# A change to a kernel

A Trainium2 kernel in raw Bass. Each change is traced through the code before it is run; then its result is given, and at the end why.

## The inputs

From the reference program:

~~~python
D_MODEL = 1024
BATCH = 1
SEQ = 512
DEPTH = 2
GRID_W = 64
CTX_LEN = 256
HEAD_DIM = 64
N_HEADS = D_MODEL // HEAD_DIM
A_HEADS = 3 * N_HEADS // 8
A_KV = 2
B_HEADS = N_HEADS // 4
C_HEADS = N_HEADS - A_HEADS - B_HEADS
C_KV = 2
MIX_WIDTH = N_HEADS * HEAD_DIM
WINDOW = 128
A_BLOCK = 128
NA_KH = 8
NA_KW = 16
NA_QCOLS = 16
NA_SLAB = NA_QCOLS + NA_KW
C_BLOCK = 128
FFN_HIDDEN = ((8 * D_MODEL + 3 * 256 - 1) // (3 * 256)) * 256
ROPE_THETA = 10000.0
EPS = 1e-6
NEG_INF = -1e30
_IN_WIDTHS = (A_HEADS * HEAD_DIM, A_KV * HEAD_DIM, A_KV * HEAD_DIM,
              B_HEADS * HEAD_DIM, B_HEADS * HEAD_DIM, B_HEADS * HEAD_DIM,
              C_HEADS * HEAD_DIM, C_KV * HEAD_DIM, C_KV * HEAD_DIM)
IN_WIDTH = sum(_IN_WIDTHS)
IN_SPLIT_POINTS = tuple(int(v) for v in np.cumsum(_IN_WIDTHS)[:-1])
kernel_name = 'hymba_style_diffusion_hybrid_block'
_drawn_inputs = setup_inputs
def setup_inputs(seed: int = 0) -> dict:
    key = jax.random.key(seed)
    ks = jax.random.split(key, 17)
    f32 = jnp.float32
    def nrm(k, shape, s):
        return jax.random.normal(k, shape, f32) * s
    return {
        'x': nrm(ks[0], (BATCH, SEQ, D_MODEL), 1.0),
        'c': nrm(ks[1], (BATCH, D_MODEL), 1.0),
        'ctx': nrm(ks[2], (BATCH, CTX_LEN, D_MODEL), 1.0),
        'c_ctx': nrm(ks[3], (D_MODEL,), 1.0),
        'w_mod': nrm(ks[4], (DEPTH, D_MODEL, 6 * D_MODEL), 0.5 * D_MODEL ** -0.5),
        'b_mod': nrm(ks[5], (DEPTH, 6 * D_MODEL), 0.01),
        'norm_attn': 1.0 + nrm(ks[6], (DEPTH, D_MODEL), 0.01),
        'norm_ffn': 1.0 + nrm(ks[7], (DEPTH, D_MODEL), 0.01),
        'w_in': nrm(ks[8], (DEPTH, D_MODEL, IN_WIDTH), D_MODEL ** -0.5),
        'qk_norm': 1.0 + nrm(ks[9], (DEPTH, 6, HEAD_DIM), 0.01),
        'sink': nrm(ks[10], (DEPTH, A_HEADS), 0.5),
        'rpb': nrm(ks[11], (DEPTH, B_HEADS, 2 * NA_KH - 1, 2 * NA_KW - 1), 0.1),
        'w_out': nrm(ks[12], (DEPTH, MIX_WIDTH, D_MODEL), MIX_WIDTH ** -0.5),
        'w_gate': nrm(ks[13], (DEPTH, D_MODEL, FFN_HIDDEN), D_MODEL ** -0.5),
        'w_up': nrm(ks[14], (DEPTH, D_MODEL, FFN_HIDDEN), D_MODEL ** -0.5),
        'w_down': nrm(ks[15], (DEPTH, FFN_HIDDEN, D_MODEL), FFN_HIDDEN ** -0.5),
    }
def setup_inputs(seed=0):
    import zlib
    import numpy as np
    out = dict(_drawn_inputs(seed))
    spreads = {}
    factors = {'b_mod': 4.519, 'norm_attn': 8.0, 'norm_ffn': 8.0, 'qk_norm': 8.0, 'sink': 8.0, 'rpb': 8.0}
    for name, (base, spread) in spreads.items():
        noise = np.random.default_rng([zlib.crc32(name.encode()), seed]).standard_normal(out[name].shape)
        drawn = base * np.exp(spread * noise) if base else spread * noise
        out[name] = __import__('jax').numpy.asarray(drawn.astype(out[name].dtype))
    for name, factor in factors.items():
        out[name] = (out[name] * factor).astype(out[name].dtype)
    return out
~~~

## The kernel

This version passes the check below. Parts that the changes do not touch are left out, as marked.

~~~python
from contextlib import ExitStack
import numpy as np
import concourse.bass as bass
from concourse import mybir
F32 = mybir.dt.float32
I32 = mybir.dt.int32
F32R = mybir.dt.float32r
F16 = mybir.dt.float16
BF16 = mybir.dt.bfloat16
ALU = mybir.AluOpType
ACT = mybir.ActivationFunctionType
AX_X = mybir.AxisListType.X
P = 128
D = 1024
KT = D // P
LAT, CTX = 512, 256
TOK = LAT + CTX
DEPTH = 2
GRID_W, ROWS = 64, 8
# ... lines 20 to 27 left out
SINK_COL = 127
# ... lines 29 to 43 left out
QKV = (
# ... lines 45 to 52 left out
N_QK = sum(w[0] != "v" for w, *_ in QKV)
O_V = [0, 0, 0, 2, 3, 1, 1, 1]
N_ROPE = sum(w in "qk" for w, *_ in QKV)
QK_UNITS = [j for j, (w, *_) in enumerate(QKV) if w[0] != "v"]
N_LOCAL = sum(w in ("kb", "qb") for w, *_ in QKV)
# ... lines 58 to 63 left out
def attention_steps(layer):
# ... lines 65 to 74 left out
    def context(o):
        for t in range(2):
            for half in range(2):
# ... lines 78 to 83 left out
                out.append(dict(group=g, q=Q_HEAD[q][half], k=K_HEAD[k][half], q0=LAT + 128 * t, k0=0, local=0,
# ... lines 85 to 117 left out
    before = [p for p in STEPS[:g] if p["layer"] == s["layer"]][-2:]
# ... lines 119 to 138 left out
    return len(s["chunks"])
def bank_order():
    out = []
    for l in range(DEPTH):
        for i in range(len(LAYER_STEPS[l]) + 4):
            if 2 <= i < len(LAYER_STEPS[l]) + 2:
                g = LAYER_STEPS[l][i - 2]
                out += [("p", upto(g, n_chunks) + c) for c in range(len(STEPS[g]["chunks"]))]
            if l == 0 and i in MOD_STEP:
                out.append(("m", MOD_STEP[i]))
    return out
# ... lines 150 to 156 stand in the diff
        at = [(nc.sbuf_base + 63) // 64 * 64]
        def place(name, shape, dt, where=None):
            size = (2 if dt in (F16, BF16) else 4) * int(np.prod(shape[1:]))
            addr = at[0] if where is None else where
            if where is None:
                at[0] += (size + 63) // 64 * 64
            return nc.alloc_sbuf_tensor_at(name, shape, dt, offset=addr)
        def sem(name):
            return stack.enter_context(nc.semaphore(name))
        x_t = place("x_t", [P, KT, TOK], F32)
        raw_w = [place(f"raw_w{i}", [P, 8, P], F32) for i in range(2)]
        split_w = [place(f"split_w{i}", [P, 2, 8, P], F32R) for i in range(2)]
# ... lines 169 to 175 stand in the diff
        window = place("window", [P, 2, P], BF16)
        columns = place("columns", [P, 3, 32], F32)
        eps = place("eps", [P, 1], F32)
        root_first = place("root_first", [P, 1], F32)
        norm_root = place("norm_root", [P, TOK // P], F32)
        norm_inv = place("norm_inv", [P, TOK // P], F32)
        q_scale = place("q_scale", [P, N_ROWS], F32)
        row_max = place("row_max", [P, 3], F32)
        score_scale = place("score_scale", [P, 3, DEPTH * 3], F32)
        v_max = place("v_max", [P, DEPTH * 4, 2], F32)
# ... lines 186 to 228 left out
        q_n = [place(f"q_n{i}", [P, LAT], F32, c0 + 6144 + i * 2048) for i in range(2)]
        q_raw = [place(f"q_raw{i}", [P, TOK], F32, c0 + 10240 + i * 3072) for i in range(2)]
        q_sin = place("q_sin", [P, LAT], F32, c0 + 16384)
# ... lines 232 to 249 left out
        acc = [stack.enter_context(nc.psum_tensor(f"acc{i}", [P, 1024], F32)) for i in range(2)]
        side = stack.enter_context(nc.psum_tensor("side", [P, 1024], F32))
        small = stack.enter_context(nc.psum_tensor("small", [P, 512], F32))
# ... lines 253 to 278 left out
        bound_step, bound_ps, act_scaled = sem("bound_step"), sem("bound_ps"), sem("act_scaled")
        hi_w, split_ready, unit_done = sem("hi_w"), sem("split_ready"), sem("unit_done")
        vec_ps, vec_ready, silu_c_ready = sem("vec_ps"), sem("vec_ready"), sem("silu_c_ready")
        masks_ready, sinks_ready = sem("masks_ready"), sem("sinks_ready")
        scale_step, rows_ready, scale_ps, scale_ready = sem("scale_step"), sem("rows_ready"), sem("scale_ps"), sem("scale_ready")
        t_ready, t_hi, t_lo = sem("t_ready"), sem("t_hi"), sem("t_lo")
        stack_in = [sem(f"stack_in{i}") for i in range(2)]
        v_step, v_scaled = sem("v_step"), sem("v_scaled")
        mod_ready, gain_ready = sem("mod_ready"), sem("gain_ready")
        xt_ps, xt_act, xt_dve = sem("xt_ps"), sem("xt_act"), sem("xt_dve")
        sq_ready, ssq_part, root_ready, inv_ready = sem("sq_ready"), sem("ssq_part"), sem("root_ready"), sem("inv_ready")
# ... lines 290 to 297 stand in the diff
        r_denom, prob_ps, prob_hi, prob_lo, o_ps, o_ready = (
            sem("r_denom"), sem("prob_ps"), sem("prob_hi"), sem("prob_lo"), sem("o_ps"), sem("o_ready"))
        o_summed = sem("o_summed")
        bias_x8, bias_ready = sem("bias_x8"), sem("bias_ready")
        ot_ps, ot_hi, ot_lo = sem("ot_ps"), sem("ot_hi"), sem("ot_lo")
        resid = sem("resid")
        silu_done, prod_done, hid_hi, hid_lo = sem("silu_done"), sem("prod_done"), sem("hid_hi"), sem("hid_lo")
        y_ps, y_act, y_dve = sem("y_ps"), sem("y_act"), sem("y_dve")
        block = stack.enter_context(nc.Block())
        def u_in(l):
            return l * (UNITS_PER_LAYER + len(ATTN_MOD))
# ... lines 309 to 332 left out
        def width(l):
            return TOK if l < DEPTH - 1 else LAT
        def parts(w):
            return [(0, 0, LAT), (1, LAT, TOK)][:1 if w == LAT else 2]
        def qk_before(j):
            return sum(w[0] != "v" for w, *_ in QKV[:j])
        def rope_before(j):
            return sum(w in "qk" for w, *_ in QKV[:j])
        def v_before(j):
            return sum(w[0] == "v" for w, *_ in QKV[:j])
        def stack_count(i):
            return sum(8 if QKV[QK_UNITS[n % N_QK]][0][0] == "k" else 4 for n in range(i % 2, i, 2))
# ... lines 345 to 347 left out
        def _(sp):
# ... lines 349 to 354 left out
                                 w_mod[0, :, D * s + n * i:D * s + n * i + n].rearrange("(k p) n -> p k n", p=P)
                                 ).then_inc(mod_start_in[i], 16)
            def load_in(l, j):
                u = u_in(l) + j
                for half in range(2):
                    c_ = QKV[j][3][half]
                    sp.dma_start(raw_w[u % 2][:, :, 64 * half:64 * half + 64],
                                 w_in[l, :, c_:c_ + 64].rearrange("(k p) n -> p k n", p=P)
                                 ).then_inc(raw_in[u % 2], 16)
            load_start(0)
            load_start(1)
# ... lines 366 to 372 stand in the diff
            sp.dma_start(sinks[:, :], bass.AP(sink.tensor, 0, [[0, P], [1, DEPTH * 6]])).then_inc(consts_in, 16)
            sp.wait_ge(xt_ps, KT)
            load_start(N_START - 1)
            n_rows = DEPTH * 4 * 15
            sp.wait_ge(zeros_set, 1)
            sp.dma_start(bias_dram.rearrange("a (b c) -> a b c", c=64), zeros[0:n_rows, :, :].broadcast_to((n_rows, 12, 64))).then_inc(zero_in, 16)
            def load_mod(n):
                ll, m = ATTN_MOD[n]
                u = u_mod(n)
                sp.wait_ge(split_ready, u - 1)
                sp.dma_start(raw_w[u % 2][:, :, :], w_mod[ll, :, P * m:P * m + P].rearrange("(k p) n -> p k n", p=P)
                             ).then_inc(raw_in[u % 2], 16)
            def inv_to_dram(l, j):
                if j not in QK_UNITS:
                    return
                i = l * N_QK + qk_before(j)
                w = TOK if QKV[j][0][0] == "k" else width(l)
# ... lines 390 to 394 left out
            def inv_from_dram(l, j):
                if j not in QK_UNITS:
                    return
                i = l * N_QK + qk_before(j)
                w = TOK if QKV[j][0][0] == "k" else width(l)
                sp.wait_ge(inv_out[i % 2], 16 * (i // 2 + 1))
                if i % N_QK < 2:
                    sp.wait_ge(scaled_ready, (2 * l + 1) * KT)
                else:
                    sp.wait_ge(q_normed, i - 1)
                for half in range(2):
                    src = bass.AP(inv_dram.tensor, (i % 2) * 2 * TOK + half * w, [[0, 64], [1, w]])
                    sp.dma_start(inv_b[i % 2][64 * half:64 * half + 64, 0:w], src).then_inc(inv_in[i % 2], 16)
            def stack_up(l, j):
                if j not in QK_UNITS:
                    return
                kind, t, _, _ = QKV[j]
                i = l * N_QK + qk_before(j)
# ... lines 413 to 424 left out
            for l in range(DEPTH):
                def load_out(j):
                    u = u_out(l) + j
                    sp.wait_ge(split_ready, ring_of[u] - 1)
                    for half in range(2):
                        rows = raw_w[u % 2][64 * half:64 * half + 64]
                        for k0, n, r0, step in ((0, 3, 192 * half, 64), (3, 2, 384 + 64 * half, 128), (5, 3, 640 + 192 * half, 64)):
                            src = bass.AP(w_out.tensor, (l * D + r0) * D + P * j, [[D, 64], [step * D, n], [1, P]])
                            sp.dma_start(rows[:, k0:k0 + n, :], src).then_inc(raw_in[u % 2], 16)
# ... lines 434 to 469 left out
                def load_bias(h, r):
                    src = bass.AP(bias_dram.tensor, ((l * 4 + h) * 15 + 7 - r) * 768, [[48, 16], [768, ROWS], [1, 48]])
                    sp.dma_start(wide[r::ROWS, h, :, :], src).then_inc(wide_in, 16)
# ... lines 473 to 484 left out
                def load_pair(f):
# ... lines 486 to 491 left out
                    for s, w in enumerate((w_gate, w_up)):
                        sp.dma_start(pair_raw[home(f)][:, s, :, :],
                                     w[l, :, f * P:f * P + P].rearrange("(k p) n -> p k n", p=P)).then_inc(pair_in[home(f)], 16)
                def load_down(ch, j):
                    u, n, f0 = u_down(l, ch) + j, CHUNKS[ch], sum(CHUNKS[:ch])
                    sp.wait_ge(split_ready, ring_of[u] - 1)
                    sp.dma_start(raw_w[u % 2][:, 0:n, :],
                                 w_down[l, f0 * P:(f0 + n) * P, P * j:P * j + P].rearrange("(k p) n -> p k n", p=P)
# ... lines 500 to 517 left out
        def _(pool):
# ... lines 519 to 521 left out
            def split(u, n):
# ... lines 523 to 526 left out
                pool.tensor_scalar(split_w[slot][:, 0, 0:n, :], raw_w[slot][:, 0:n, :], 1.0, 0.0,
                                   ALU.mult, ALU.add).then_inc(hi_w, 1)
# ... lines 529 to 531 left out
            for l in range(DEPTH):
                def rope_cos(j):
                    if not 0 <= j < 16 or QKV[j][0] not in "qk":
                        return
                    i = l * N_ROPE + rope_before(j)
                    pool.wait_ge(q_normed, l * N_QK + qk_before(j) + 1)
                    if l == 0 and i == 0:
                        pool.wait_ge(consts_in, N_CONST * 16)
                    qi = l * N_QK + qk_before(j)
                    pool.tensor_tensor(q_raw[qi % 2][:, 0:LAT], q_n[i % 2][:, :], cos[:, :], ALU.mult).then_inc(q_cos_ready, 1)
# ... lines 542 to 551 left out
                def bias_tables(h, i):
                    if h == 0 and i == 0:
                        if l == 0:
                            pool.wait_ge(consts_in, N_CONST * 16)
                        pool.wait_ge(wide_in, 16 * 4 * ROWS * (l + 1))
                        pool.wait_ge(unit_done, u_in(l) + 16)
                    if i == 0:
                        pool.tensor_scalar(wide[:, h, :, :], wide[:, h, :, :], score_scale[:, 1, 3 * l + 1:3 * l + 2], 0.0,
                                           ALU.mult, ALU.add).then_inc(bias_x8, 1)
# ... lines 561 to 566 left out
                def minus_top(g):
# ... lines 568 to 570 left out
                    pool.tensor_scalar(stat[:, 1, i:i + 1], stat[:, 0, i:i + 1], score_scale[:, 2, gi:gi + 1], SHIFT, ALU.mult,
                                       ALU.add).then_inc(neg_top, 1)
                def take_output(k):
# ... lines 574 to 578 left out
                    if k == 0:
                        pool.wait_ge(t_lo, N_QK * (l + 1))
                    r = stat[:, 3, i:i + 4].rearrange("p (s a) -> p s a", a=1).broadcast_to((P, 4, HD))
                    if k == 6 and not s["local"]:
                        for p in range(2):
                            pool.wait_ge(stack_in[p], 16 * stack_count(N_QK * (l + 1) + p))
                    if s["local"]:
                        pool.tensor_tensor(o[:, 0:4, s["o"]:s["o"] + HD], o_sum[gk % 2][:, :, :], r, ALU.mult).then_inc(o_ready, 1)
                    else:
                        pool.tensor_tensor(o[:, 4:6, s["o"]:s["o"] + 2 * HD].rearrange("p t (h d) -> p t h d", h=2),
                                           o_sum[gk % 2][:, :, :].rearrange("p (t h) d -> p t h d", h=2),
                                           r.rearrange("p (t h) d -> p t h d", h=2), ALU.mult).then_inc(o_ready, 1)
# ... lines 591 to 607 left out
                def split_pair(f, s):
# ... lines 609 to 611 left out
                    pool.tensor_scalar(raw, raw, weight_scale[:, 1, 2 * f + s:2 * f + s + 1], 0.0, ALU.mult, ALU.add
# ... lines 613 to 636 left out
        def _(pe):
            pe.wait_ge(vecs_in, N_VECS * 16)
            pe.wait_ge(ident_in, 16)
            pe.transpose(small[:, 0:P], rows_v[:, :], ident[:, :])
            pe.transpose(small[:, P:P + N_ROWS], rows_c[:, :], ident[0:N_ROWS, 0:N_ROWS]).then_inc(vec_ps, 1)
            pe.wait_ge(x_in, 16)
            pe.wait_ge(ctx_in, 16)
            for k in range(KT):
                if k >= 2:
                    pe.wait_ge(xt_act if k % 2 == 0 else xt_dve, k // 2)
                for t in range(6):
                    mm = pe.transpose(acc[k % 2][:, P * t:P * t + P], tokens[:, t, P * k:P * k + P], ident[:, :])
                mm.then_inc(xt_ps, 1)
            pe.wait_ge(rows_ready, 1)
            pe.transpose(side[:, 0:N_ROWS], rows_s[:, :], ident[0:N_ROWS, 0:N_ROWS]).then_inc(scale_ps, 1)
# ... lines 652 to 679 left out
            def first_modulations(i):
# ... lines 681 to 685 left out
                ps = acc[1][0:2, 512:1024] if i == 1 else small[0:2, :]
# ... lines 687 to 690 left out
            def turn_first_modulations(i):
# ... lines 692 to 694 left out
                for a in range(2 * START_TILES):
                    mm = pe.transpose(mod_ps[:, 2 * a:2 * a + 2], mod_rows[:, 512 * i + P * a:512 * i + P * a + P], ident[0:2, 0:2])
# ... lines 697 to 709 left out
            def spread_inverse(nu, w):
                pe.wait_ge(inv_ready, nu + 1)
                for t in range(w // P):
                    mm = pe.matmul(side[:, P * t:P * t + P], norm_inv[:, t:t + 1].broadcast_to((P, P)), ident[:, :],
                                   start=True, stop=True)
                mm.then_inc(inv_spread, 1)
            def dense_tile(slot, weights, k, n, moving, w):
                for part in (0, 1, 2):
                    for a, b in ((0, 512), (512, TOK))[:1 if w == LAT else 2]:
# ... lines 719 to 743 left out
            for l in range(DEPTH):
# ... lines 745 to 763 left out
                def after_copy(j):
                    if not 0 <= j < 16:
                        return
                    kind, t, _, _ = QKV[j]
# ... lines 768 to 770 left out
                    if kind[0] == "v":
                        pe.wait_ge(qkv_copied, l * 16 + j + 1)
                        src = raw_q[j % 3]
                        if kind == "v":
                            for i in range(6):
                                mm = pe.transpose(side[:, P * i:P * i + P], src[:, P * i:P * i + P], ident[:, :])
                        else:
                            pe.wait_ge(q_row, l * N_QK + qk_before(j))
                            for i in range(8):
                                a = ROWS * SLAB[i // 2] + P * (i % 2)
                                pe.transpose(side[:, P * i:P * i + P], src[:, a:a + P], ident[:, :])
                            for i in range(2):
                                mm = pe.transpose(mod_ps[:, 256 + P * i:256 + P * i + P], src[:, LAT + P * i:LAT + P * i + P], ident[:, :])
                        mm.then_inc(v_ps, 1)
                    else:
                        pe.wait_ge(q_sq, l * N_QK + qk_before(j) + 1)
                        if l == 0 and qk_before(j) == 0:
                            pe.wait_ge(consts_in, N_CONST * 16)
                        i = l * N_QK + qk_before(j)
# ... lines 790 to 793 left out
                            pe.wait_ge(v_ready, 4 * (l + 1))
                        for t in range(tiles):
                            c = t
                            mm = pe.matmul(mod_ps[:, c:c + tiles + 1:tiles], sq[slot][:, P * t:P * t + P],
                                           pair_ones[:, 0:P:64], start=True, stop=True)
                        mm.then_inc(q_ssq, 1)
                def turn_inv(j):
                    if not 0 <= j < 16 or QKV[j][0][0] == "v":
                        return
                    i = l * N_QK + qk_before(j)
# ... lines 804 to 817 stand in the diff
                        pe.wait_ge(split_ready, ring_of[u] + 1)
                        if j >= 2:
                            pe.wait_ge(qkv_copied, l * 16 + j - 1)
                            if QKV[j - 2][0][0] != "v":
                                pe.wait_ge(q_sq, l * N_QK + qk_before(j - 2) + 1)
                        elif l == 0:
                            pe.wait_ge(xt_act, 4)
                            pe.wait_ge(xt_dve, 4)
                        else:
                            pe.wait_ge(resid, 32 * l)
                        if j == 0:
                            pe.wait_ge(split_ready, ring_of[u] + 2)
                            dense_pair(split_w, act, TOK, in_tile)
# ... lines 831 to 837 stand in the diff
                    i = g - LAYER_STEPS[l][0]
                    if i == 0:
                        pe.wait_ge(qkv_copied, l * 16 + 15)
                        pe.wait_ge(q_sq, N_QK * (l + 1) - 1)
                    elif i == 1:
                        pe.wait_ge(qkv_copied, l * 16 + 16)
                        pe.wait_ge(q_sq, N_QK * (l + 1))
                    if g == 0:
                        pe.wait_ge(masks_ready, 1)
                    if i in (0, 1):
                        pe.wait_ge(stack_in[i], 16 * stack_count(l * N_QK + N_QK - N_LOCAL + i))
                    if s["group"] == "B" and (g == LAYER_STEPS[l][0] or STEPS[g - 1]["group"] != "B"):
                        for p in range(2):
                            pe.wait_ge(stack_in[p], 16 * stack_count(N_QK * (l + 1) + p))
# ... lines 852 to 855 left out
                    pieces = [(at_, LAT, CTX, None)]
# ... lines 857 to 872 left out
                def turn(g):
# ... lines 874 to 876 left out
                    for c, (a, b) in enumerate(s["chunks"], c0_):
                        if BANK_AT["p", c] % 3 == 2 and c - upto(LAYER_STEPS[l][0], n_chunks) < 3:
                            pe.wait_ge(q_row, N_QK * (l + 1))
                        free_bank(("p", c))
                        for t in range(a, b, P):
                            mm = pe.transpose(turned_at[BANK_AT["p", c] % 3][:, t - a:t - a + P], prob[g % 3][:, 1 + t:1 + t + P], ident[:, :])
                        mm.then_inc(prob_ps, 1)
                def weigh(g):
                    s = STEPS[g]
                    i = g - LAYER_STEPS[l][0]
                    if i == 0:
                        pe.wait_ge(v_ready, 4 * (l + 1))
                        pe.wait_ge(q_ready, N_ROPE * (l + 1))
# ... lines 890 to 893 left out
                    for t, vc in enumerate(s["v"]):
                        pe.matmul(small[:, at_:at_ + 128], prob_t[g % 4][:, 0, P * t:P * t + P], v[:, 2 * vc:2 * vc + 128],
                                  start=(t == 0), stop=False)
                        mm = pe.matmul(small[:, at_:at_ + HD], prob_t[g % 4][:, 1, P * t:P * t + P], v[:, 2 * vc:2 * vc + HD],
# ... lines 898 to 916 left out
                def outputs_to_features(m):
                    if m >= 2:
                        pe.wait_ge(ot_lo, l * KT + m - 1)
                    for t in range(n_t):
                        mm = pe.transpose((side, acc[1])[m % 2][:, P * t:P * t + P], o[:, t, P * m:P * m + P], ident[:, :])
# ... lines 922 to 942 left out
                for ch, n in enumerate(CHUNKS):
                    f0 = sum(CHUNKS[:ch])
                    pe.wait_ge(resid, 32 * l + KT * (ch + 1) - 1)
                    def late_modulation(i):
# ... lines 947 to 950 left out
                        for a in range(tiles):
                            for b in range(streams):
                                at_ = (b * tiles + a) * P
                                mm = pe.matmul(small[:, streams * a + b:streams * a + b + 1], mod_acc[i % 2][:, at_:at_ + P],
# ... lines 955 to 992 left out
            for t in range(4):
# ... lines 994 to 996 left out
                for k in range(KT):
                    mm = pe.transpose(acc[t % 2][:, P * k:P * k + P], x_t[:, k, P * t:P * t + P], ident[:, :])
                mm.then_inc(y_ps, 1)
        @block.scalar
        def _(sc):
            sc.dma_start(ident[:, :], k_ident[:, :]).then_inc(ident_in, 16)
# ... lines 1003 to 1017 left out
            def squares(nu, w, ready, between=None):
                for k in range(KT):
# ... lines 1020 to 1022 left out
                    if k == 0:
                        if nu % 2:
                            sc.wait_ge(q_normed, N_QK * (nu // 2 + 1))
# ... lines 1026 to 1029 left out
                    elif nu % 2:
                        sc.wait_ge(q_ssq, N_QK * (nu // 2 + 1))
                    elif nu:
                        sc.wait_ge(ssq_done, nu)
                    dst = sq[k % 2] if k else inv
                    sc.activation(dst[:, 0:w], x_t[:, k, 0:w], ACT.Square).then_inc(sq_ready, 1)
# ... lines 1036 to 1051 left out
            for l in range(DEPTH):
# ... lines 1053 to 1063 left out
                def take_rows(i):
                    sc.wait_ge(mod_start_done, i + 1)
                    src = acc[1][0:2, 512:1024] if i == 1 else small[0:2, :]
                    sc.activation(mod_rows[:, 512 * i:512 * i + 512], src, ACT.Copy).then_inc(mod_rows_ready, 1)
# ... lines 1068 to 1072 left out
                def take_root(j):
                    if not 0 <= j < 16 or QKV[j][0][0] == "v":
                        return
                    i = l * N_QK + qk_before(j)
                    w = TOK if QKV[j][0][0] == "k" else width(l)
                    n = 2 * w // P
                    sc.wait_ge(q_ssq, i + 1)
                    if i >= 2:
                        sc.wait_ge(q_inv, i - 1)
                    sc.activation(root_tok[i % 2][:, 0:n], mod_ps[:, 0:n], ACT.Sqrt, bias=eps[:, 0:1],
                                  scale=1.0 / HD).then_inc(q_root, 1)
                def take_row(j):
                    if not 0 <= j < 16 or QKV[j][0][0] == "v":
                        return
                    i = l * N_QK + qk_before(j)
                    n = 12 if QKV[j][0][0] == "k" else 2 * width(l) // P
                    sc.wait_ge(q_turned, i + 1)
# ... lines 1090 to 1095 stand in the diff
                    i = l * N_QK + qk_before(j)
                    w = TOK if QKV[j][0][0] == "k" else width(l)
                    sc.wait_ge(t_ready, i + 1)
                    if i >= 2:
                        sc.wait_ge(stack_in[i % 2], 16 * stack_count(i))
                    sc.activation(q_split[i % 2][:, 0, 0:w], q_raw[i % 2][:, 0:w], ACT.Copy).then_inc(t_hi, 1)
                for j in range(16):
                    take_root(j - 1)
                    if j < 16:
                        kind, t, _, _ = QKV[j]
                        slot = (u_in(l) + j) % 2
# ... lines 1107 to 1115 left out
                        if j >= 3 and QKV[j - 3][0][0] == "v":
                            sc.wait_ge(v_ps, l * 4 + v_before(j - 2))
                        elif j >= 3:
                            sc.wait_ge(q_normed, l * N_QK + qk_before(j - 2))
                        if kind == "vb":
                            sc.activation(by_col(raw[:, 0:LAT]), acc[slot][:, 0:LAT].rearrange("p (r c) -> p r c", r=ROWS), ACT.Copy, scale=vs)
                            sc.activation(raw[:, LAT:TOK], acc[slot][:, LAT:TOK], ACT.Copy, scale=vs).then_inc(qkv_copied, 1)
                        elif kind == "v":
                            sc.activation(raw[:, 0:w], acc[slot][:, 0:w], ACT.Copy, scale=vs).then_inc(qkv_copied, 1)
                        else:
                            sc.activation(raw[:, 0:w], acc[slot][:, 0:w], ACT.Copy).then_inc(qkv_copied, 1)
                        if kind[0] != "v":
                            if qk_before(j) >= 2:
                                sc.wait_ge(q_ssq, l * N_QK + qk_before(j) - 1)
# ... lines 1130 to 1135 stand in the diff
                    s = STEPS[g]
                    i, n, gi = g - LAYER_STEPS[l][0], s["n"], 3 * l + "ABC".index(s["group"])
                    sc.wait_ge(neg_top, g + 1)
                    if i >= 3:
                        sc.wait_ge(prob_ps, upto(g - 2, n_chunks))
                    src = acc[g % 2][:, SINK_COL:SINK_COL + 1 + n] if s["sink"] else acc[g % 2][:, 0:n]
                    sc.activation(prob[g % 3][:, 1 - s["sink"]:1 + n], src, ACT.Exp, bias=stat[:, 1, i:i + 1],
                                  scale=score_scale[:, 0, gi:gi + 1], accum_out=stat[:, 2, i:i + 1]).then_inc(exps, 1)
                def take_modulation(n):
                    ps = turned_at[BANK_AT["m", n] % 3]
                    if n < len(ATTN_MOD):
                        sc.wait_ge(unit_done, u_mod(n) + 1)
# ... lines 1148 to 1176 left out
                for m in range(KT):
                    vs = v_scale[:, 4 * l + O_V[m], 1:2]
                    sc.wait_ge(ot_ps, l * KT + m + 1)
                    if m in (3, 4):
                        i = sc.activation(act[:, 0, m, 0:LAT].rearrange("p (r c) -> p c r", r=ROWS),
                                          (side, acc[1])[m % 2][:, 0:LAT].rearrange("p (c r) -> p c r", r=ROWS), ACT.Copy, scale=vs)
                        if w == TOK:
                            i = sc.activation(act[:, 0, m, LAT:TOK], (side, acc[1])[m % 2][:, LAT:TOK], ACT.Copy, scale=vs)
# ... lines 1185 to 1243 left out
        def _(ve):
# ... lines 1245 to 1247 left out
            ve.tensor_copy(vecs[:, :], small[:, 0:P + N_ROWS]).then_inc(vec_ready, 1)
# ... lines 1249 to 1252 left out
            ve.tensor_scalar(row_max[0:N_ROWS, 1:2], row_max[0:N_ROWS, 0:1], 2.0 ** -11, 2.0 ** -30, ALU.mult, ALU.max).then_inc(scale_step, 1)
# ... lines 1254 to 1257 left out
            ve.tensor_scalar(rows_s[:, :], ones[0:N_ROWS, :], row_max[0:N_ROWS, 2:3], None, ALU.mult).then_inc(rows_ready, 1)
# ... lines 1259 to 1263 left out
            def modulations(i):
# ... lines 1265 to 1272 left out
                ve.scalar_tensor_tensor(out=gain[:, 0, 0, k0:k1, :], in0=mod[:, 0, KT + k0:KT + k1, :], scalar=1.0, in1=g,
                                        op0=ALU.add, op1=ALU.mult).then_inc(gain_ready, 1)
                ve.wait_ge(gain_ready, i + 1)
            def gains(l, which):
                m0, n = KT * (1 + 3 * which), 1 if (l, which) == (1, 1) else 2
                g = vecs[:, 64 * l + 48 + KT * which:64 * l + 56 + KT * which].rearrange("p (m a) -> p m a", a=1).broadcast_to((P, KT, n))
                ve.scalar_tensor_tensor(out=gain[:, l, which, :, 0:n], in0=mod[:, l, m0:m0 + KT, 0:n], scalar=1.0, in1=g,
                                        op0=ALU.add, op1=ALU.mult).then_inc(gain_ready, 1)
# ... lines 1281 to 1286 left out
            ve.tensor_tensor(fold[:, :], ident[0:4, 0:2], ident[0:4, 2:4], ALU.add).then_inc(silu_split, 1)
# ... lines 1288 to 1294 left out
            def finish_scales():
                ve.wait_ge(consts_in, N_CONST * 16)
                ve.tensor_copy(ident16[:, :], ident[:, :])
                ve.tensor_copy(window[:, :, :], window32[:, :, :]).then_inc(masks_ready, 1)
                ve.wait_ge(scale_ready, 1)
                pairs = q_scale[:, 2 * KT:N_ROWS].rearrange("p (g s) -> p g s", s=2)
                isig = score_scale[:, 1, :].rearrange("p (g s) -> p g s", s=1)
                ve.scalar_tensor_tensor(out=isig, in0=pairs[:, :, 0:1], scalar=1.0 / SCALE, in1=pairs[:, :, 1:2],
                                        op0=ALU.mult, op1=ALU.mult).then_inc(scale_ready, 1)
# ... lines 1304 to 1306 left out
                ve.tensor_scalar(score_scale[:, 2, :], score_scale[:, 0, :], -1.0, None, ALU.mult).then_inc(scale_ready, 1)
                for l in range(DEPTH):
                    ve.tensor_scalar(sinks[:, 6 * l:6 * l + 6], sinks[:, 6 * l:6 * l + 6], score_scale[:, 1, 3 * l:3 * l + 1], None,
                                     ALU.mult).then_inc(sinks_ready, 1)
                g = vecs[:, P + 2 * KT:P + N_ROWS]
                ve.tensor_tensor(g, g, q_scale[:, 2 * KT:N_ROWS], ALU.mult).then_inc(scale_ready, 1)
                ve.wait_ge(sinks_ready, DEPTH)
                ve.wait_ge(scale_ready, 5)
            def normed(nu, l, w):
# ... lines 1316 to 1333 left out
                for k in range(KT):
# ... lines 1335 to 1341 left out
                    for b, a0_, a1_ in parts(w):
                        i = ve.scalar_tensor_tensor(out=staged[k % 2][:, a0_:a1_], in0=x_t[:, k, a0_:a1_],
                                                    scalar=gain[:, l, nu % 2, k, b:b + 1], in1=side[:, a0_:a1_],
                                                    op0=ALU.mult, op1=ALU.mult)
# ... lines 1346 to 1349 left out
            def residual(slot, xk, l, gate_tile, w):
                for b, a0_, a1_ in parts(w):
                    i = ve.scalar_tensor_tensor(out=xk[:, a0_:a1_], in0=acc[slot][:, a0_:a1_], scalar=gate_tile[:, b:b + 1],
                                                in1=xk[:, a0_:a1_], op0=ALU.mult, op1=ALU.add)
                i.then_inc(resid, 1)
            for l in range(DEPTH):
                w = width(l)
                normed(2 * l, l, TOK)
                def take_values(j):
                    if not 0 <= j < 16:
                        return
                    kind, t, grp, _ = QKV[j]
# ... lines 1362 to 1377 left out
                def inverse(j):
                    if not 0 <= j < 16 or QKV[j][0][0] == "v":
                        return
                    i = l * N_QK + qk_before(j)
                    n = 12 if QKV[j][0][0] == "k" else 2 * w // P
# ... lines 1383 to 1386 left out
                def norm_tile(j):
                    if not 0 <= j < 16 or QKV[j][0][0] == "v":
                        return
                    kind, t, grp, _ = QKV[j]
                    i = l * N_QK + qk_before(j)
# ... lines 1392 to 1400 left out
                    if wq == TOK:
                        ve.scalar_tensor_tensor(out=staged[:, LAT:TOK], in0=raw[:, LAT:TOK], scalar=g, in1=inv_[:, LAT:TOK],
                                                op0=ALU.mult, op1=ALU.mult)
                    if kind in "qk":
                        r = l * N_ROPE + rope_before(j)
                        if r >= 2:
                            ve.wait_ge(q_ready, r - 1)
                        ve.scalar_tensor_tensor(out=q_n[r % 2][:, :], in0=raw[:, 0:LAT], scalar=g, in1=inv_[:, 0:LAT],
                                                op0=ALU.mult, op1=ALU.mult).then_inc(q_normed, 1)
                    else:
                        rc = dict(r=ROWS)
                        ve.wait_ge(q_ready, l * N_ROPE + rope_before(j))
                        ve.scalar_tensor_tensor(out=staged[:, 0:LAT].rearrange("p (c r) -> p c r", **rc),
                                                in0=raw[:, 0:LAT].rearrange("p (r c) -> p c r", **rc), scalar=g,
                                                in1=inv_[:, 0:LAT].rearrange("p (r c) -> p c r", **rc),
                                                op0=ALU.mult, op1=ALU.mult).then_inc(q_normed, 1)
                        ve.wait_ge(q_normed, i + 1)
                        ve.sem_inc(t_ready, 1)
                def largest(j):
                    if not 0 <= j < 16 or QKV[j][0][0] != "v":
# ... lines 1421 to 1428 left out
                    ve.tensor_scalar(v_scale[:, i, 1:2], v_max[:, i, 0:1], 2.0 ** -14, 2.0 ** -60, ALU.mult, ALU.max).then_inc(v_step, 1)
                    ve.wait_ge(v_step, 3 * i + 3)
                    ve.reciprocal(v_scale[:, i, 0:1], v_scale[:, i, 1:2]).then_inc(v_scaled, 1)
                def round_low(j):
                    if j not in QK_UNITS:
                        return
                    i = l * N_QK + qk_before(j)
                    wq = TOK if QKV[j][0][0] == "k" else w
                    ve.wait_ge(t_hi, i + 1)
                    ve.tensor_tensor(q_split[i % 2][:, 1, 0:wq], q_raw[i % 2][:, 0:wq], q_split[i % 2][:, 0, 0:wq],
                                     ALU.subtract).then_inc(t_lo, 1)
                def rotate(j):
                    if not 0 <= j < 16 or QKV[j][0] not in "qk":
# ... lines 1442 to 1451 stand in the diff
                    ve.tensor_tensor(q_raw[i % 2][:, 0:LAT], q_raw[i % 2][:, 0:LAT], q_sin[:, :], ALU.add).then_inc(q_ready, 1)
                    ve.wait_ge(q_ready, r + 1)
                    ve.sem_inc(t_ready, 1)
                for m in range(1, 16):
                    largest(m - 1)
                    if l == 0 and m == 2:
                        finish_scales()
                    rotate(m - 4)
                    take_values(m - 2)
                    inverse(m - 2)
# ... lines 1462 to 1464 left out
                def top_of(g):
# ... lines 1466 to 1477 left out
                    src = acc[g % 2][:, SINK_COL:SINK_COL + 1 + n] if s["sink"] else acc[g % 2][:, 0:n]
                    ve.reduce_max(stat[:, 0, i:i + 1], src, AX_X).then_inc(top, 1)
                def minus_top(g):
# ... lines 1481 to 1483 left out
                    ve.tensor_scalar(stat[:, 1, i:i + 1], stat[:, 0, i:i + 1], score_scale[:, 2, gi:gi + 1], SHIFT, ALU.mult,
# ... lines 1485 to 1491 left out
                def sum_outputs(k):
# ... lines 1493 to 1499 left out
                    ve.tensor_reduce(o_sum[gk % 2][:, :, :], small[:, :].rearrange("p (s h d) -> p s d h", s=4, h=2), AX_X,
# ... lines 1501 to 1524 left out
                ve.scalar_tensor_tensor(out=halves[0], in0=ffn_gain, scalar=2.0 * D, in1=ffn_gain, op0=ALU.mult, op1=ALU.mult
                                        ).then_inc(bound_step, 1)
                ve.scalar_tensor_tensor(out=halves[1], in0=ffn_shift, scalar=2.0, in1=ffn_shift, op0=ALU.mult, op1=ALU.mult
# ... lines 1528 to 1530 left out
                def scale_activations():
# ... lines 1532 to 1536 left out
                    ve.tensor_scalar(back, act_bound[:, 0:1], 2.0 ** 50, 2.0 ** -63, ALU.mult, ALU.max).then_inc(act_scaled, 1)
# ... lines 1538 to 1540 left out
                    ve.tensor_scalar(ffn_gain, ffn_gain, scale, None, ALU.mult).then_inc(act_scaled, 1)
                    ve.tensor_scalar(ffn_shift, ffn_shift, scale, None, ALU.mult).then_inc(act_scaled, 1)
                def scale_weights(f):
# ... lines 1544 to 1548 left out
                    ve.tensor_scalar(weight_scale[:, 0, cols], weight_bits[:, :], 2.0 ** 50, 2.0 ** -63, ALU.mult, ALU.max
                                     ).then_inc(scale_back, 1)
                    ve.wait_ge(scale_back, n + 1)
                    ve.tensor_scalar(weight_scale[:, 2, cols], weight_scale[:, 0, cols], act_scale[:, l, 1:2], None, ALU.mult)
                    ve.reciprocal(weight_scale[:, 1, cols], weight_scale[:, 0, cols]).then_inc(weight_scaled, 1)
                for m in range(KT):
                    vs = v_scale[:, 4 * l + O_V[m], 1:2]
                    ve.wait_ge(ot_hi, l * KT + m + 1)
                    if m in (3, 4):
                        i = ve.scalar_tensor_tensor(out=act[:, 1, m, 0:LAT].rearrange("p (r c) -> p c r", r=ROWS),
                                                    in0=(side, acc[1])[m % 2][:, 0:LAT].rearrange("p (c r) -> p c r", r=ROWS), scalar=vs,
                                                    in1=act[:, 0, m, 0:LAT].rearrange("p (r c) -> p c r", r=ROWS).bitcast(F32),
                                                    op0=ALU.mult, op1=ALU.subtract)
                        if w == TOK:
                            i = ve.scalar_tensor_tensor(out=act[:, 1, m, LAT:TOK], in0=(side, acc[1])[m % 2][:, LAT:TOK], scalar=vs,
                                                        in1=act[:, 0, m, LAT:TOK].bitcast(F32), op0=ALU.mult, op1=ALU.subtract)
                    else:
                        i = ve.scalar_tensor_tensor(out=act[:, 1, m, 0:w], in0=(side, acc[1])[m % 2][:, 0:w], scalar=vs,
                                                    in1=act[:, 0, m, 0:w].bitcast(F32), op0=ALU.mult, op1=ALU.subtract)
# ... lines 1568 to 1579 left out
                for ch, n in enumerate(CHUNKS):
                    f0 = sum(CHUNKS[:ch])
                    def product(f):
# ... lines 1583 to 1587 left out
                        ve.scalar_tensor_tensor(out=prod[:, 0:w], in0=acc[1][:, 0:w], scalar=weight_scale[:, 2, 2 * f + 1:2 * f + 2],
                                                in1=silu_g[:, 0:w], op0=ALU.mult, op1=ALU.mult).then_inc(prod_done, 1)
# ... lines 1590 to 1594 left out
                    def add_late(i):
                        ll, m, tiles, streams = LATE[i]
                        ve.wait_ge(mod_sum, i + 1)
                        ve.tensor_tensor(mod[:, ll, m:m + tiles, 0:streams], small[:, 0:4].rearrange("p (a b) -> p a b", b=streams),
# ... lines 1599 to 1601 left out
                    def late_modulation(i):
# ... lines 1603 to 1605 left out
                        for h, (which, half) in enumerate(LATE_HALVES):
# ... lines 1607 to 1609 left out
                            for k in range(KT):
                                for b in range(streams):
# ... lines 1612 to 1617 left out
                                    if k == 0:
                                        s = ve.tensor_scalar(kw["out"], kw["in0"], kw["scalar"], None, ALU.mult)
                                    else:
                                        s = ve.scalar_tensor_tensor(**kw, in1=kw["out"], op0=ALU.mult, op1=ALU.add)
# ... lines 1622 to 1639 left out
                                add_late(len(LATE) - 3 + j // 2)
                            if j == 4:
                                ve.wait_ge(mod_late, len(LATE))
                                gains(1, 0)
                                gains(1, 1)
                        continue
                    for j in range(KT):
                        ve.wait_ge(unit_done, u_down(l, ch) + j + 1)
                        residual(j % 2, x_t[:, j, :], l, mod[:, l, 5 * KT + j, :], w)
            for t in range(1, 4, 2):
                ve.wait_ge(y_ps, t + 1)
# ... lines 1651 to 1663 stand in the diff
    cos = np.ascontiguousarray(np.cos(ang).astype(f).T[p % 32])
    sin = np.ascontiguousarray(np.sin(ang).astype(f).T[p % 32] * np.where(p % 64 < 32, f(-1), f(1))[:, None])
    i = np.arange(P)
    window = np.stack([np.where(i[None, :] >= i[:, None], 0, NEG), np.where(i[None, :] <= i[:, None], 0, NEG)], 1).astype(f)
    columns = np.zeros((P, 3, 32), f)
    for cb in (0, 1, 3):
        col = 16 * cb + p // ROWS
        first = np.clip(col - 8, 0, GRID_W - 16)
# ... lines 1672 to 1678 stand in the diff
def kernel(**inputs):
    import concourse.bacc as _bacc
    from concourse.bass_utils import run_bass_kernel_spmd as _run
    nc = _bacc.Bacc("TRN2", target_bir_lowering=False, num_devices=1)
    consts = shape_constants()
    arrays, args = {}, []
    for name in _INS + list(consts):
        a = np.ascontiguousarray(inputs[name] if name in inputs else consts[name])
        arrays[f"in_{name}"] = a
        args.append(nc.dram_tensor(f"in_{name}", a.shape, mybir.dt.from_np(a.dtype), kind="ExternalInput").ap())
    args.append(nc.dram_tensor("out_0", (1, LAT, D), F32, kind="ExternalOutput").ap())
# ... lines 1690 to 1692 left out
~~~

## The check

Each version is built for the chip and then run in the instruction-level simulator with its race detector on. The run must end, and the outputs must be finite and agree with the reference within bounds. A version can fail by a data race, a semaphore race, a deadlock, NaN or inf, wrong values, a read of memory that it has not written, or a refusal by the build. The simulator fills memory that was never written with NaN and refuses most reads of bytes that still belong to an earlier tile. The race detector takes semaphore waits and drains, with what follows from them, as order. Queue order serves between TensorE's matmuls and transposes, except in the row-tile case below; on another engine it does not order a compute instruction's write after an earlier compute instruction's read, whatever the distance. It also counts as data races, when nothing orders them, two engines on one PSUM bank and 32-partition quadrant, reads included; two matmuls from different row tiles of one tiling mode into one bank and quadrant; and two Pool instructions in which different Q7 cores both read or both write the same 16 partitions, the cores being counted from each operand's start partition. A wait on an engine's compute instruction covers its earlier compute instructions. Most reads of SBUF or PSUM bytes last written under another tensor's name are refused, padding included.

## Change 1, to the kernel above

~~~diff
--- before.py
+++ after.py
@@ -150,7 +150,7 @@
 BANKS = bank_order()
 BANK_AT = {item: i for i, item in enumerate(BANKS)}
 def trunk(nc, x, c, ctx, c_ctx, w_mod, b_mod, norm_attn, norm_ffn, w_in, qk_norm, sink, rpb, w_out,
-          w_gate, w_up, w_down, k_ident, k_pairs, k_swap, k_cos, k_sin, k_window, k_columns, out):
+          w_gate, w_up, w_down, k_ident, k_pairs, k_cos, k_sin, k_window, k_columns, out):
     inv_dram = nc.dram_tensor("inv_rows", [2, 2, TOK], F32, kind="Internal").ap()
     bias_dram = nc.dram_tensor("bias_rows", [DEPTH * 4 * 15, 16 * 48], F32, kind="Internal").ap()
     with ExitStack() as stack:
@@ -169,7 +169,6 @@
         ident16 = place("ident16", [P, P], BF16)
         ident = place("ident", [P, P], F32)
         pair_ones = place("pair_ones", [P, P], F32)
-        swap = place("swap", [P, P], F32)
         ones = place("ones", [P, P], F32)
         cos = place("cos", [P, LAT], F32)
         sin = place("sin", [P, LAT], F32)
@@ -290,8 +289,8 @@
         inv_spread = sem("inv_spread")
         scaled_ready, h_hi, h_lo = sem("scaled_ready"), sem("h_hi"), sem("h_lo")
         qkv_copied, q_sq, q_ssq, q_root, q_inv = sem("qkv_copied"), sem("q_sq"), sem("q_ssq"), sem("q_root"), sem("q_inv")
-        q_normed, q_swapped, q_cos_ready, q_sin_ready, q_ready = (
-            sem("q_normed"), sem("q_swapped"), sem("q_cos_ready"), sem("q_sin_ready"), sem("q_ready"))
+        q_normed, swap_in, q_cos_ready, q_sin_ready, q_ready = (
+            sem("q_normed"), sem("swap_in"), sem("q_cos_ready"), sem("q_sin_ready"), sem("q_ready"))
         v_ps, v_ready, v_hi = sem("v_ps"), sem("v_ready"), sem("v_hi")
         scores, biased, sink_set, top, neg_top, exps = (
             sem("scores"), sem("biased"), sem("sink_set"), sem("top"), sem("neg_top"), sem("exps"))
@@ -366,7 +365,7 @@
             load_in(0, 0)
             load_in(0, 1)
             load_start(2)
-            for dst, src in ((pair_ones, k_pairs), (swap, k_swap), (cos, k_cos), (sin, k_sin)):
+            for dst, src in ((pair_ones, k_pairs), (cos, k_cos), (sin, k_sin)):
                 sp.dma_start(dst[:, :], src[:, :]).then_inc(consts_in, 16)
             sp.dma_start(window32[:, :, :], k_window[:, :, :]).then_inc(consts_in, 16)
             sp.dma_start(columns[:, :, :], k_columns[:, :, :]).then_inc(consts_in, 16)
@@ -804,14 +803,6 @@
                     n = 12 if QKV[j][0][0] == "k" else 2 * width(l) // P
                     pe.wait_ge(q_inv, i + 1)
                     pe.transpose(mod_ps[0:n, 32:32 + P], inv_tok[i % 2][:, 0:n], ident[:, :]).then_inc(q_turned, 1)
-                def after_norm(j):
-                    if not 0 <= j < 16 or QKV[j][0] not in "qk":
-                        return
-                    i = l * N_ROPE + rope_before(j)
-                    pe.wait_ge(q_normed, l * N_QK + qk_before(j) + 1)
-                    if i >= 1:
-                        pe.wait_ge(q_sin_ready, i)
-                    pe.matmul(small[:, 0:LAT], swap[:, :], q_n[i % 2][:, :], start=True, stop=True).then_inc(q_swapped, 1)
                 for j in range(16):
                     if j < 16:
                         u = u_in(l) + j
@@ -831,7 +822,6 @@
                         elif j >= 2:
                             dense(u % 2, split_w[u % 2], 8, act, TOK if QKV[j][0][0] != "q" else width(l),
                                   lambda k: turn_inv(j - 2) if k == 4 else None)
-                    after_norm(j - 3)
                     after_copy(j - 1)
                 def score(g):
                     s = STEPS[g]
@@ -1090,6 +1080,15 @@
                     if i >= 2:
                         sc.wait_ge(inv_out[i % 2], 16 * (i // 2))
                     sc.activation(inv_row[i % 2][0:n, :], mod_ps[0:n, 32:32 + P], ACT.Copy).then_inc(q_row, 1)
+                def swap_halves(j):
+                    if not 0 <= j < 16 or QKV[j][0] not in "qk":
+                        return
+                    r = l * N_ROPE + rope_before(j)
+                    sc.wait_ge(q_normed, l * N_QK + qk_before(j) + 1)
+                    if r:
+                        sc.wait_ge(q_ready, r)
+                    for p in range(0, P, 32):
+                        sc.dma_start(q_sin[p:p + 32, :], q_n[r % 2][p ^ 32:(p ^ 32) + 32, :]).then_inc(swap_in, 16)
                 def round_high(j):
                     if j not in QK_UNITS:
                         return
@@ -1130,6 +1129,7 @@
                             else:
                                 sc.wait_ge(ssq_done, 2 * l + 1)
                             sc.activation(sq[slot][:, 0:w], acc[slot][:, 0:w], ACT.Square).then_inc(q_sq, 1)
+                    swap_halves(j - 3)
                     take_row(j - 1)
                     round_high(j - 3)
                 def softmax(g):
@@ -1442,10 +1442,8 @@
                         return
                     kind, t, _, _ = QKV[j]
                     r = l * N_ROPE + rope_before(j)
-                    ve.wait_ge(q_swapped, r + 1)
-                    if r:
-                        ve.wait_ge(q_ready, r)
-                    ve.tensor_tensor(q_sin[:, :], small[:, 0:LAT], sin[:, :], ALU.mult).then_inc(q_sin_ready, 1)
+                    ve.wait_ge(swap_in, 64 * (r + 1))
+                    ve.tensor_tensor(q_sin[:, :], q_sin[:, :], sin[:, :], ALU.mult).then_inc(q_sin_ready, 1)
                     ve.wait_ge(q_sin_ready, r + 1)
                     ve.wait_ge(q_cos_ready, r + 1)
                     i = l * N_QK + qk_before(j)
@@ -1651,13 +1649,12 @@
                 ve.tensor_copy(tokens[:, t, :], acc[1][:, :]).then_inc(y_dve, 1)
 N_ROWS = 2 * KT + DEPTH * 6
 N_VECS = 4 + 3 * DEPTH
-N_CONST = 7
+N_CONST = 6
 def shape_constants():
     f = np.float32
     p = np.arange(P)
     ident = np.eye(P, dtype=f)
     pairs = (p[:, None] // 64 == p[None, :] // 64).astype(f)
-    swap = (p[:, None] == (p[None, :] ^ 32)).astype(f)
     t = np.arange(LAT)
     inv = (f(10000.0) ** (-np.arange(16, dtype=f) / f(16))).astype(f)
     ang = np.concatenate([(t // GRID_W).astype(f)[:, None] * inv, (t % GRID_W).astype(f)[:, None] * inv], 1)
@@ -1672,7 +1669,7 @@
         key = SLAB[cb] + np.arange(32)
         ok = (key[None, :] >= first[:, None]) & (key[None, :] < first[:, None] + 16)
         columns[:, VARIANT[cb]] = np.where(ok, 0, NEG)
-    return {"k_ident": ident, "k_pairs": pairs, "k_swap": swap, "k_cos": cos, "k_sin": sin.astype(f),
+    return {"k_ident": ident, "k_pairs": pairs, "k_cos": cos, "k_sin": sin.astype(f),
             "k_window": window, "k_columns": columns}
 _INS = ['x', 'c', 'ctx', 'c_ctx', 'w_mod', 'b_mod', 'norm_attn', 'norm_ffn', 'w_in', 'qk_norm', 'sink', 'rpb',
         'w_out', 'w_gate', 'w_up', 'w_down']
~~~

### Trace

1. Hunks in order.
 - The `trunk` signature loses `k_swap`.
 - The 512-byte-per-partition tensor `swap` goes, so later addresses move down 512.
 - Semaphore `q_swapped` becomes `swap_in`.
 - The constants loop on `sp` has three DMAs where it had four.
 - PE loses `after_norm` (a matmul into `small[:, 0:512]`, with its waits on `q_normed` and `q_sin_ready`) and the call `after_norm(j - 3)`.
 - ScalarE gains `swap_halves(j)`: four DMAs from `q_n[r % 2]` to `q_sin`, each adding 16 to `swap_in`. It is called as `swap_halves(j - 3)` before `take_row(j - 1)` and `round_high(j - 3)`.
 - `rotate` on VectorE waits for `swap_in` and multiplies `q_sin` in place.
 - `N_CONST` goes 7 to 6, and `swap` leaves `shape_constants`.

2. Arguments and constants. The dict is now k_ident, k_pairs, k_cos, k_sin, k_window, k_columns, the same order as the signature. `consts_in` receives pairs, cos, sin, window, columns and sinks: 6 x 16 = 96 = `N_CONST * 16`. Printed waits use `N_CONST`, so none asks for 112. `sin` is read in `rotate(m - 4)`, first at m = 4 or later. VectorE has passed `ve.wait_ge(consts_in, N_CONST * 16)` in `finish_scales` at m == 2. That closes.

3. Is the permutation the same? The old matmul gave out[m] = sum over k of swap[k, m] * q_n[k], which is q_n[m ^ 32]. The new loop has p = 0, 32, 64, 96 with sources 32, 0, 96, 64. Row p + a receives row (p ^ 32) + a, and for a < 32 that is (p + a) ^ 32. The values are equal. All 128 partitions and 512 columns of `q_sin` are written under that name before VectorE reads them. Both sides are [32, 512] F32 in SBUF, with partitions in dim 0, no cast and no transpose. The Trainium skill's DMA page allows plain copies issued from ACT. Legal.

4. Count on `swap_in`. Unit r adds 4 x 16 = 64 and the wait is `64 * (r + 1)`: r = 0 needs 64, r = 4 needs 320, and the last needs 64 times the number of rope units. The DMA page warns that DMAs in flight on one semaphore can fill each other's count. Could an increment of unit r + 1 meet the wait of unit r? Unit r + 1 is issued only after `sc.wait_ge(q_ready, r + 1)`. That value comes from the add in `rotate` of unit r, which stands after its own wait for 64(r + 1). Only four DMAs are ever open, and the wait asks for their full sum. No partial mixture satisfies it.

5. Write to `q_sin` against older accesses. For r = 1, DMA data lands over bytes that VectorE wrote with the multiply and read with the add for r = 0. `sc.wait_ge(q_ready, 1)` covers the add, and with it the earlier multiply. For the first unit of layer 1, r is `N_ROPE`, and the wait covers the last rotation of layer 0. Ordered.

6. Read of `q_n` against its writers. The source is written by the `scalar_tensor_tensor` that increments `q_normed`. The wait is `l * N_QK + qk_before(j) + 1`, that unit's own number. The next writer of slot r % 2 is unit r + 2, after `ve.wait_ge(q_ready, r + 1)`. Rotation r had waited for all 64 increments, so the DMA reads have ended. Pool's cosine product also reads `q_n`, and two reads do no harm. Ordered.

7. `q_sin` is placed at c0 + 16384, in a region other tensors may overlay; those placements are left out. Does the DMA start earlier than the old VectorE write, relative to another owner of those bytes? The old write followed a PE matmul at PE iteration j. The new DMA follows `q_normed` on VectorE, in an iteration of ScalarE that has already copied unit j out of `acc`. Dense work of the previous layer precedes that copy, and all earlier VectorE work precedes `q_normed`. Nothing printed shows an owner alive at that point.

8. Deadlock on ScalarE. At iteration j the new waits are `q_normed` of unit j - 3 and `q_ready` >= r.
 - The first: before the copy of unit j stands `sc.wait_ge(q_normed, l * N_QK + qk_before(j - 2))`. For a non-v unit j - 3 this is qk_before(j - 3) + 1, the same value. No new hold arises.
 - The second: the preceding rope unit is at most j - 4, and its `round_high` ran in iteration j - 1 or earlier. That waited for `t_ready`, which `rotate` raises after `ve.wait_ge(q_ready, r + 1)`. This too is already met, and across layers the `weigh` wait on `q_ready` of `N_ROPE * (l + 1)` comes much earlier.

9. The other half of the cycle: `round_high(j - 3)` waits for rotation j - 3, which needs `swap_in`. The DMAs are issued before `round_high(j - 3)` in the same iteration, with only `take_row(j - 1)` between; they do not depend on it. VectorE reaches `rotate(j - 3)` at m = j + 1, a place it already had to reach for that `round_high`. The calls run from unit 0 at j = 3 to unit 12 at j = 15, as the old PE calls did, and `rotate` is called up to unit 11; only the rope units among them issue DMAs. No cycle.

10. Waits lost on PE. Did `q_normed` of unit j - 3 protect a later PE write? Accumulators keep `qkv_copied` and `q_sq` waits. The `vb` transposes into `mod_ps` keep `q_row`. The sum-of-squares matmul into `mod_ps` at iteration j must follow `take_row(j - 2)`, which the old wait on unit j - 3 could not supply. Its protection must therefore stand elsewhere; lines 790 to 793 are left out. The v transposes into `side` have lines 768 to 770 left out too, so that part is not decided here.

11. Bank `small`. Its next PE writer in a layer is `weigh`, at i == 0 behind `pe.wait_ge(q_ready, N_ROPE * (l + 1))`. In layer 1 that follows VectorE's `add_late` reads of `small` by VectorE's order. In layer 0 each ScalarE `take_rows` read of `small` lies before the modulation that it feeds in the first norm. Removing a writer and a reader adds no bank conflict.

12. Lost order for VectorE through `q_swapped`. Reuse of `inv_tok[i % 2]` needs the PE transpose of unit i - 2. The chain `q_turned`, `take_row`, `q_row`, `inv_dram`, `inv_in`, norm of i - 2 carries it for the units with rotation. The exact waits in lines 1383 to 1386 are left out.

13. In-place multiply: inputs `q_sin` and `sin` both start at partition 0, so the different-quadrant hang of the VectorE page does not apply. Output equals input elementwise, with one semaphore before the add. Fine.

14. Weighing. No fault follows from the printed lines. The riskiest new access is the DMA overwrite of the single `q_sin`, closed by `sc.wait_ge(q_ready, r)`. What remains is a hidden PE order that leaned on `after_norm`. A pass is expected.

Verdict before the run: it passes the check (chance of passing: 87 in 100).

### Result

The version passed the check. It also gave the right result on a Trainium2 chip.

## Why change 1 passed

A near version deadlocked:

~~~text
DeadlockException: Deadlock detected!
simulate(): machine quiescent with 42 timeline(s) still parked — deadlock:
  core 0 I-1101: parked on SemWait { wait: SyncWait { sync_type: semaphore, id: 190, ant_name: Some("q_normed"), wait_mode: sem_ge_imm, wait_value: Some(2), wait_reg: None }, receive_overhead_ns: 35 }
  core 0 I-14815: parked on SemWait { wait: SyncWait { sync_type: semaphore, id: 116, ant_name: Some("q_turned"), wait_mode: sem_ge_imm, wait_value: Some(3), wait_reg: None }, receive_overhead_ns: 4 }
[cut]
~~~

From that version to this one:

~~~diff
--- before.py
+++ after.py
@@ -1130,6 +1130,6 @@
                                 sc.wait_ge(ssq_done, 2 * l + 1)
                             sc.activation(sq[slot][:, 0:w], acc[slot][:, 0:w], ACT.Square).then_inc(q_sq, 1)
+                    swap_halves(j - 3)
                     take_row(j - 1)
-                    swap_halves(j - 3)
                     round_high(j - 3)
                 def softmax(g):
~~~

The fragile place is the position of `swap_halves(j - 3)` in ScalarE's in-order loop, before `take_row(j - 1)`. VectorE runs `rotate(m - 4)` before `inverse(m - 2)`. At m = j + 1 it therefore finishes rotation j - 3, behind `ve.wait_ge(swap_in, 64 * (r + 1))`, before it can start the inverse of unit j - 1. PE's `turn_inv` for that unit waits for `q_inv`, and `take_row(j - 1)` waits for its `q_turned`.

With `take_row` first, the cycle is: ScalarE waits for `q_turned`, PE for `q_inv`, VectorE for `swap_in`, and the four DMAs stand behind ScalarE's own wait. The near version's message shows a timeline parked on `q_turned` at 3, which is the wait `take_row` makes for i = 2. A `q_normed` wait for 2 is parked too, likely a follower. The message, cut short, names neither the engines nor `swap_in`.

In this version the DMAs need only `q_normed` and earlier `q_ready` values, so VectorE can move on. Before the change, PE fed `rotate` through `after_norm(j - 3)`, ahead of the later iteration's `turn_inv(j - 1)`. The deciding rule is the in-order streams and waits of the code. Data order on the single `q_sin` is kept by `sc.wait_ge(q_ready, r)` and by the wait for all 64 increments.

The trace in hindsight. The forecast was right. Steps 4 to 6 close the data and semaphore hazards, and steps 8 and 9 look for a deadlock. Step 9 is incomplete: it says "with only `take_row(j - 1)` between; they do not depend on it", but never asks whether `take_row` depends on the DMAs. It does, through `inverse(m - 2)` behind `rotate(m - 4)`, and step 9's reasoning about `round_high` would also have let the near version through. Steps 7, 10 and 12 rested on left-out lines. The pass settles their doubts for the checker; the chip run gave the right result and no more.

To carry over. When work that feeds another engine moves onto an in-order queue, trace each wait beside the new call back through the consuming engine's program order, to see whether that wait needs the new work itself.
